# A change to a kernel

A Trainium2 kernel in Tile. Each change is traced through the code before it is run; then its result is given, and at the end why.

## The inputs

From the reference program:

~~~python
D_MODEL = 2048
BATCH = 1
SEQ = 256
DEPTH = 2
HEAD_DIM = 64
N_Q_HEADS = 16
N_KV_HEADS = 4
Q_PER_KV = N_Q_HEADS // N_KV_HEADS
ATTN_WIDTH = N_Q_HEADS * HEAD_DIM
KV_WIDTH = N_KV_HEADS * HEAD_DIM
WINDOW = 128
BLOCK = 128
ROPE_THETA = 10000.0
SGU_GROUPS = 8
SGU_GROUP_DIM = 128
SGU_WIDTH = SGU_GROUPS * SGU_GROUP_DIM
CHUNK = 128
N_BRANCHES = 2
D_FF = ((-(-8 * D_MODEL // 3) + 255) // 256) * 256
IN_WIDTH = ATTN_WIDTH + 2 * KV_WIDTH + 2 * SGU_WIDTH + N_BRANCHES * D_MODEL
EPS = 1e-6
kernel_name = "hybrid_gated_swa_sgu_block"
_drawn_inputs = setup_inputs
def setup_inputs(seed: int = 0) -> dict:
    key = jax.random.key(seed)
    ks = jax.random.split(key, 17)
    D = D_MODEL
    def nrm(k, shape, scale):
        return jax.random.normal(k, shape, jnp.float32) * scale
    return {
        "x": nrm(ks[0], (BATCH, SEQ, D), 1.0),
        "mix_norm": 1.0 + nrm(ks[1], (DEPTH, D), 0.02),
        "w_in": nrm(ks[2], (DEPTH, D, IN_WIDTH), D ** -0.5),
        "q_norm": 1.0 + nrm(ks[3], (DEPTH, HEAD_DIM), 0.02),
        "k_norm": 1.0 + nrm(ks[4], (DEPTH, HEAD_DIM), 0.02),
        "sinks": nrm(ks[5], (DEPTH, N_Q_HEADS), 0.5),
        "sgu_ln_g": 1.0 + nrm(ks[6], (DEPTH, SGU_WIDTH), 0.02),
        "sgu_ln_b": nrm(ks[7], (DEPTH, SGU_WIDTH), 0.02),
        "w_spatial": nrm(ks[8], (DEPTH, SGU_GROUPS, CHUNK, CHUNK), 0.5 * CHUNK ** -0.5),
        "b_spatial": 1.0 + nrm(ks[9], (DEPTH, SGU_GROUPS, CHUNK), 0.02),
        "w_attn_branch": nrm(ks[10], (DEPTH, ATTN_WIDTH, D), ATTN_WIDTH ** -0.5),
        "w_sgu_branch": nrm(ks[11], (DEPTH, SGU_WIDTH, D), SGU_WIDTH ** -0.5),
        "w_out": nrm(ks[12], (DEPTH, D, D), D ** -0.5),
        "ffn_norm": 1.0 + nrm(ks[13], (DEPTH, D), 0.02),
        "w_gate": nrm(ks[14], (DEPTH, D, D_FF), D ** -0.5),
        "w_up": nrm(ks[15], (DEPTH, D, D_FF), D ** -0.5),
        "w_down": nrm(ks[16], (DEPTH, D_FF, D), D_FF ** -0.5),
    }
def setup_inputs(seed=0):
    import zlib
    import numpy as np
    out = dict(_drawn_inputs(seed))
    spreads = {}
    factors = {'mix_norm': 4.044,
     'q_norm': 8.0,
     'k_norm': 8.0,
     'sinks': 197.044,
     'sgu_ln_g': 24.456,
     'sgu_ln_b': 24.146,
     'b_spatial': 5.525,
     'ffn_norm': 10.292}
    for name, (base, spread) in spreads.items():
        noise = np.random.default_rng([zlib.crc32(name.encode()), seed]).standard_normal(out[name].shape)
        drawn = base * np.exp(spread * noise) if base else spread * noise
        out[name] = __import__('jax').numpy.asarray(drawn.astype(out[name].dtype))
    for name, factor in factors.items():
        out[name] = (out[name] * factor).astype(out[name].dtype)
    return out
~~~

## The kernel

This version passes the check below. Parts that the changes do not touch are left out, as marked.

~~~python
from contextlib import ExitStack
import concourse.bass as bass
import concourse.tile as tile
from concourse import mybir
from concourse.masks import make_identity
from concourse._compat import with_exitstack
F32 = mybir.dt.float32
F32R = mybir.dt.float32r
AF = mybir.ActivationFunctionType
ALU = mybir.AluOpType
AX = mybir.AxisListType
P = 128
NT = 2
S = P * NT
D = 2048
DEPTH = 2
HD = 64
NQ = 16
NKV = 4
QW = NQ * HD
KVW = NKV * HD
G = 8
SW = G * P
FF = 5632
CW = 512
NCH = D // CW
EPS = 1e-6
B = 32
CW2 = 2 * CW
N_WARM = 8
N_RAW = 4
N_HIGH = 6
N_LOW = 5
N_BIG = 24
G_WAIT = 5
Q_FIRST = 15
Q_STEP = 4
LOAD_BY = (1, 1, 2, 3)
ROUNDS = ((0, 1, 2, 3), (4, 5, 6, 7), (8, 9, 10))
M_OUT, M_FFN, M_DOWN = 1, 1, 1
GELU_A = 0.044715
GELU_C = 0.7978845608028654
@with_exitstack
def hybrid_trunk(ctx: ExitStack, tc: tile.TileContext, x, mix_norm, w_in, q_norm, k_norm, sinks,
                 sgu_ln_g, sgu_ln_b, w_spatial, b_spatial, w_attn_branch, w_sgu_branch, w_out,
                 ffn_norm, w_gate, w_up, w_down, cosine, sine, out):
    nc = tc.nc
    const = ctx.enter_context(tc.tile_pool(name="const", bufs=1))
    lay = ctx.enter_context(tc.tile_pool(name="lay", bufs=1))
    big = ctx.enter_context(tc.tile_pool(name="big", bufs=N_BIG))
    wraw = ctx.enter_context(tc.tile_pool(name="wraw", bufs=N_RAW))
    wsum = ctx.enter_context(tc.tile_pool(name="wsum", bufs=1))
    whigh = ctx.enter_context(tc.tile_pool(name="whigh", bufs=N_HIGH))
    wlow = ctx.enter_context(tc.tile_pool(name="wlow", bufs=N_LOW))
    tmp = ctx.enter_context(tc.tile_pool(name="tmp", bufs=4))
    small = ctx.enter_context(tc.tile_pool(name="small", bufs=3))
    ps_acc = ctx.enter_context(tc.tile_pool(name="ps_acc", bufs=1, space=bass.MemoryType.PSUM))
    ps_at = ctx.enter_context(tc.tile_pool(name="ps_at", bufs=3, space=bass.MemoryType.PSUM))
# ... lines 59 to 62 left out
    def nm(s):
        uid[0] += 1
        return f"{s}_{uid[0]}"
    def slot(shape, dt=F32, name="s"):
        return big.tile(shape, dt, tag="s4", name=nm(name))
    def temp(shape=(P, CW), name="t"):
        return tmp.tile(list(shape), F32, tag="t2", name=nm(name))
    def tiny(n, name, bufs=None):
        return small.tile([P, n], F32, tag=f"{name}{n}", name=nm(name), bufs=bufs)
    O_KV, O_U, O_V, O_GATE = QW, QW + 2 * KVW, QW + 2 * KVW + SW, QW + 2 * KVW + 2 * SW
    NF = FF // CW
    PRODUCTS = ("11", "t1", "t2", "22", "t3", "21", "t4")
    class Job:
        def __init__(self, cols, units=None, m=0):
            self.cols = cols
            self.wide = cols[0].shape[1] == CW2
            self.pair = self.wide or len(cols) == 2
            self.units = units if units is not None else list(range(cols[0].shape[0] // CW))
            self.m = m
            self.steps = []
    jobs, loads, parts = [], [], []
    def load_of(job, u, h=None):
        ks = slice(u * CW, (u + 1) * CW) if h is None else slice(u * CW + h * 2 * P, u * CW + (h + 1) * 2 * P)
        loads.append((job, [c[ks, :].rearrange("(k p) n -> p k n", p=P) for c in job.cols]))
        return len(loads) - 1
    def add_job(cols, units=None, m=0):
        job = Job(cols, units, m)
        jobs.append(job)
        held = {}
        for u in job.units[:m]:
            held[u] = load_of(job, u, 0), load_of(job, u, 1)
        for i, name in enumerate(PRODUCTS if m else ()):
            for n, u in enumerate(job.units[:m]):
                a, b = held[u]
                v = {"11": (a, 0), "12": (a, 1), "21": (b, 0), "22": (b, 1), "new": (f"sum{len(jobs)}_{u}", 0)}
                dst, one, two = {"11": ("11", 0, 0), "22": ("22", 0, 0), "21": ("21", 0, 0),
                                 "t1": ("new", "12", "11"), "t2": ("11", "22", "new"),
                                 "t3": ("12", "22", "12"), "t4": ("new", "21", "11")}[name]
                parts.append((v[dst], one and (v[one], v[two]), b))
                job.steps.append((name, u, n == m - 1))
        for u in job.units[m:]:
            if not job.pair:
                a = load_of(job, u)
                for h in range(2):
                    parts.append(((a, h), None, a))
                    job.steps.append(("whole", u, (h, 0)))
            else:
                for h in range(2):
                    a = load_of(job, u, h)
                    for c in range(2):
                        parts.append(((a, c), None, a))
                        job.steps.append(("whole", u, (h, c)))
    for l in range(DEPTH):
        wl = w_in[l]
        for o in (0, None)[::-1 if l == 0 else 1]:
            add_job([wl[:, o:o + CW2] if o is not None else wl[:, O_KV:O_KV + CW]])
        for o in (O_V, O_U, O_GATE, O_GATE + CW2):
            add_job([wl[:, o:o + CW2]])
        for o in (0, CW2):
            add_job([w_attn_branch[l, :, o:o + CW2]])
        for o in (0, CW2):
            add_job([wl[:, O_GATE + D + o:O_GATE + D + o + CW2]])
            add_job([w_sgu_branch[l, :, o:o + CW2]])
        for o in (0, CW2):
            add_job([w_out[l, :, o:o + CW2]], m=M_OUT)
        for fs in ROUNDS:
            for f in fs[::2]:
                if f + 1 < NF:
                    for w in (w_gate, w_up):
                        add_job([w[l, :, f * CW:(f + 2) * CW]], m=M_FFN)
                else:
                    add_job([w[l, :, f * CW:(f + 1) * CW] for w in (w_gate, w_up)], m=M_FFN)
            for o in (0, CW2):
                add_job([w_down[l, :, o:o + CW2]], units=list(fs), m=M_DOWN)
    last_use = {}
    for i, (dst, total, newest) in enumerate(parts):
        for n in (dst[0], newest, *(w[0] for w in total or ())):
            last_use[n] = i
    class Stream:
        def __init__(self):
            self.raws, self.sums = [], {}
            self.highs, self.parts = [], []
            self.summed = 0
            self.at = 0
        def load(self):
            while len(self.raws) < len(loads):
                n = len(self.raws) - N_RAW
                if n >= 0 and last_use[n] >= len(self.parts):
                    return
                self.fetch()
        def fetch(self):
            job, srcs = loads[len(self.raws)]
            raw = wraw.tile([P, 2 * CW2], F32, tag="raw", name=nm("raw"))
# ... lines 156 to 172 left out
        def raw(self, at):
            n, j = at
            if isinstance(n, int):
                return self.raws[n][j]
            if n not in self.sums:
                self.sums[n] = wsum.tile([P, 2, CW], F32, tag="sum", name=nm("sum"))
            return self.sums[n]
        def pieces(self, i):
            return [slice(0, 1), slice(1, 2)] if i < 2 else [slice(0, 2)]
        def add(self):
            dst, total, _ = parts[self.summed]
            self.summed += 1
            if total:
                nc.vector.tensor_tensor(out=self.raw(dst), in0=self.raw(total[0]), in1=self.raw(total[1]),
                                        op=ALU.subtract)
        def high(self):
            i = len(self.highs)
            raw = self.raw(parts[i][0])
            hi = whigh.tile([P, 2, CW], F32R, tag="hi", name=nm("whi"))
            for k in self.pieces(i):
                nc.scalar.activation(hi[:, k, :], raw[:, k, :], AF.Copy)
            self.highs.append(hi)
        def low(self):
            i = len(self.parts)
            raw, hi = self.raw(parts[i][0]), self.highs[i]
            lo = wlow.tile([P, 2, CW], F32R, tag="lo", name=nm("wlo"))
            for k in self.pieces(i):
                nc.vector.tensor_tensor(out=lo[:, k, :], in0=raw[:, k, :], in1=hi[:, k, :].bitcast(F32),
                                        op=ALU.subtract)
            self.parts.append((hi, lo))
        def fill(self, upto):
            n = len(parts)
            while True:
                if len(self.highs) < min(upto + 1, n) and self.summed > len(self.highs):
                    self.high()
                elif len(self.parts) < min(upto, n) and len(self.highs) > len(self.parts):
                    self.low()
                elif self.summed < min(upto + 2, n):
                    self.add()
                else:
                    break
            self.load()
        def next(self):
            self.fill(self.at + min(N_LOW, 1 + self.at))
            self.at += 1
            return self.parts[self.at - 1]
    stream = Stream()
    steps = []
    slot_no = [0]
    coming = []
    def after(n, fn):
        steps.append((slot_no[0] + n, fn))
    def soon(fn):
        coming.append(fn)
    def flush():
        while coming:
            coming.pop(0)()
    def tick(n=1, first=None):
        slot_no[0] += n
        if first is not None:
            first()
        due = [s for s in steps if s[0] <= slot_no[0]]
        steps[:] = [s for s in steps if s[0] > slot_no[0]]
        for _, fn in sorted(due, key=lambda s: s[0]):
            fn()
    xs = const.tile([P, NT, D], F32, name="xs")
# ... lines 239 to 246 left out
    ident = const.tile([P, P], F32, name="ident")
# ... lines 248 to 250 left out
    table = const.tile([P, 1], F32, name="table")
    nc.scalar.activation(table, warm[:, :1], AF.Copy)
    pw_ = ps_at.tile([P, P], F32, tag="at", name="pwarm")
    for i in range(N_WARM):
        nc.tensor.matmul(pw_, warm, warm, start=True, stop=True)
    pf = ps_at.tile([P, CW], F32, tag="at", name="pf")
    nc.tensor.transpose(pf[:, :16], first_rows, ident[:16, :16])
    first_cols = const.tile([P, 16], F32, name="first_cols")
    nc.vector.tensor_copy(first_cols, pf[:, :16])
    neg_half = const.tile([P, 24], F32, name="neg_half")
    nc.gpsimd.memset(neg_half, -0.5)
    def bcast(dst, row):
        nc.gpsimd.dma_start(dst, row.unsqueeze(0).to_broadcast([P, row.shape[0]]))
    def rsqrt(dst, src, n):
        nc.gpsimd.tensor_tensor(out=dst, in0=src, in1=neg_half[:, :n], op=ALU.pow)
    banks = [0, 1, 2, 3, 4]
    job_no = [0]
    def acc(b):
        return ps_acc.tile([P, CW], F32, tag=f"acc{b}", name=nm("acc"))
    def three(ps, a, b, hi, lo, first, last):
        nc.tensor.matmul(ps, a, hi, start=first, stop=False, skip_group_check=True)
        nc.tensor.matmul(ps, a, lo, start=False, stop=False, skip_group_check=True)
        nc.tensor.matmul(ps, b, hi, start=False, stop=last, skip_group_check=True)
    def run(units, done):
        job = jobs[job_no[0]]
        job_no[0] += 1
        held = {}
        begun = set()
        n = 4 if job.pair else 2
        own = [acc(b) for b in banks[:n]]
        if job.m:
            a, e, x, y = own
            ps = [[x, y], [e, a]]
            banks[:] = [banks[4], banks[2], banks[3], banks[1], banks[0]]
            into = {"11": a, "t1": e, "t2": a, "22": e, "t3": a, "21": x, "t4": y}
            begun = {id(x), id(y)}
        else:
            ps = [own[2 * c:2 * c + 2] for c in range(n // 2)]
            banks[:] = banks[n:] + banks[:n]
        left = [sum(1 for s in job.steps if s[0] == "whole" and s[2][1] == c) for c in range(len(ps))]
        def kept(name, src):
            held[name] = temp(name=name)
            nc.scalar.activation(held[name], src, AF.Copy)
        for n, (name, u, at) in enumerate(job.steps):
            hi, lo = stream.next()
            flush()
            unit = units[u]
            if name != "whole":
                p = into[name]
                for k in range(2):
                    ah, al = unit.block(name, k)
                    three(p, ah, al, hi[:, k, :], lo[:, k, :], id(p) not in begun, at and k == 1)
                    begun.add(id(p))
                if at:
                    if name == "11":
                        nc.scalar.activation(x, a, AF.Copy)
                    elif name == "t1":
                        kept("p5", e)
                    elif name == "t2":
                        kept("u2", a)
                    elif name == "t3":
                        nc.scalar.activation(y, a, AF.Copy)
                    elif name == "t4":
                        nc.vector.tensor_tensor(out=e, in0=e, in1=held["u2"], op=ALU.add)
                        nc.vector.tensor_tensor(out=a, in0=a, in1=held["p5"], op=ALU.add)
                if n < len(job.steps) - 1:
                    tick(0.5)
                continue
            h, c = at
            left[c] -= 1
            for t in range(NT):
                p = ps[c][t]
                for kk in range(2):
                    k = 2 * h + kk
                    three(p, unit.hi[:, k, t * P:(t + 1) * P], unit.lo[:, k, t * P:(t + 1) * P], hi[:, kk, :], lo[:, kk, :],
                          id(p) not in begun, left[c] == 0 and kk == 1)
                    begun.add(id(p))
            tick(1, (lambda: done(c, ps[c])) if left[c] == 0 else None)
            if stream.at == len(parts):
                flush()
    class Unit:
        def __init__(self, sums):
            self.hi = slot([P, 4, S], F32R, "uh")
            self.lo = slot([P, 4, S], F32R, "ul")
            if sums:
                self.shi = slot([P, 4, 2, P], F32R, "sh")
                self.slo = slot([P, 4, 2, P], F32R, "sl")
        def block(self, name, k):
            if name in ("11", "21", "t4"):
                kk, t = {"11": (k, 0), "21": (2 + k, 0), "t4": (2 + k, 1)}[name]
                return tuple(w[:, kk, t * P:(t + 1) * P] for w in (self.hi, self.lo))
            i = {"t1": 0, "t2": 1, "t3": 2, "22": 3}[name]
            return self.shi[:, i, k, :], self.slo[:, i, k, :]
    def flat(v):
        return v.rearrange("p a b -> p (a b)") if len(v.shape) == 3 else v.rearrange("p a b c -> p (a b c)")
    def gathered(dst, src):
        blk = slot([P, 4, 4, NT, B], name="blk")
        for t in range(NT):
            nc.vector.transpose(blk[:, :, :, t, :].rearrange("p j k c -> p k j c"),
                                src[:, t, :].rearrange("p (k j c) -> p k j c", j=4, c=B))
        ov = dst.rearrange("p k (t i c) -> p i (k t) c", t=NT, c=B)
        for i in range(4):
            for j in range(4):
                nc.gpsimd.dma_start(ov[j * B:(j + 1) * B, i],
                                  blk[i * B:(i + 1) * B, j].rearrange("p k t c -> p (k t) c"))
    def transposed(units, c, src, scale=None, cols=None, on_pe=False, sums=False, at_once=False):
        unit = Unit(sums)
        def scaled(k):
            return (scale or 1.0) if cols is None else cols[:, k:k + 1]
        def highs(k0, n, src_t):
            step = n if cols is None else 1
            for k in range(0, n, step):
                nc.scalar.activation(unit.hi[:, k0 + k:k0 + k + step, :], src_t[:, k:k + step, :], AF.Copy,
                                     scale=scaled(k0 + k))
        def lows(k0, n, src_t):
            step = n if cols is None else 1
            for k in range(0, n, step):
                kk = slice(k0 + k, k0 + k + step)
                nc.vector.scalar_tensor_tensor(
                    out=flat(unit.lo[:, kk, :]), in0=flat(src_t[:, k:k + step, :]), scalar=scaled(k0 + k),
                    in1=flat(unit.hi[:, kk, :].bitcast(F32)), op0=ALU.mult, op1=ALU.subtract)
        def low(hi, lo, full):
            nc.vector.tensor_tensor(out=flat(lo), in0=flat(full), in1=flat(hi.bitcast(F32)), op=ALU.subtract)
        def ready():
            units[c] = unit
        def combined(f, n):
            s4 = slot([P, 4, 2, P], name="sums")
            a11, a12, a21, a22 = (f[:, 2 * h:2 * h + 2, t * P:(t + 1) * P] for t in range(2) for h in range(2))
            def first():
                for i, (p, q, op) in enumerate(((a21, a22, ALU.add), (s4[:, 0], a11, ALU.subtract),
                                                (a11, a21, ALU.subtract), (a12, s4[:, 1], ALU.subtract))):
                    nc.vector.tensor_tensor(out=s4[:, i], in0=p, in1=q, op=op)
                nc.scalar.activation(unit.hi, f, AF.Copy)
            def second():
                low(unit.hi, unit.lo, f)
                nc.scalar.activation(unit.shi, s4, AF.Copy)
            def third():
                low(unit.shi, unit.slo, s4)
                ready()
            for i, fn in enumerate((first, second, third)):
                after(n + i, fn)
        if on_pe:
            pts = []
            for b in range(2):
                pt = ps_at.tile([P, 2, S], F32, tag="at", name=nm("pt"))
                for kk in range(2):
                    k = 2 * b + kk
                    for t in range(NT):
                        nc.tensor.transpose(pt[:, kk, t * P:(t + 1) * P], src[:, t, k * P:(k + 1) * P], ident)
                highs(2 * b, 2, pt)
                pts.append(pt)
            def rest():
                for b in range(2):
                    lows(2 * b, 2, pts[b])
                ready()
            if at_once:
                rest()
            else:
                after(1, rest)
            return
        tt = slot([P, 4, S], name="tt")
        gathered(tt, src)
        if not sums:
            after(G_WAIT, lambda: highs(0, 4, tt))
            after(G_WAIT + 1, lambda: (lows(0, 2, tt[:, 0:2]), lows(2, 2, tt[:, 2:4]), ready()))
            return
        def scale_all():
            if cols is not None or scale is not None:
                for k in range(4) if cols is not None else (None,):
                    kk = slice(0, 4) if k is None else slice(k, k + 1)
                    nc.scalar.activation(tt[:, kk], tt[:, kk], AF.Copy, scale=scaled(k))
        after(G_WAIT, scale_all)
        combined(tt, G_WAIT + 1)
    class Norm:
        def __init__(self, cols):
            self.cols = cols
            self.ss = [tiny(NCH, f"ss{t}", 2) for t in range(NT)]
            self.units = [None] * NCH
        def squares(self, c):
            for t in range(NT):
                junk = temp(name="junk")
                nc.scalar.activation(junk, xs[:, t, c * CW:(c + 1) * CW], AF.Square,
                                     accum_out=self.ss[t][:, c:c + 1])
        def unit(self, c, on_pe=False, sums=False, at_once=False):
            transposed(self.units, c, xs[:, :, c * CW:(c + 1) * CW], cols=self.cols[:, 4 * c:4 * c + 4],
                       on_pe=on_pe, sums=sums, at_once=at_once)
        def finish(self):
            self.r, self.rh, self.rr = [], [], []
            for t in range(NT):
                v = tiny(1, f"var{t}", 2)
                nc.vector.tensor_reduce(out=v, in_=self.ss[t], axis=AX.X, op=ALU.add)
                nc.vector.tensor_scalar(out=v, in0=v, scalar1=1.0 / D, scalar2=EPS, op0=ALU.mult, op1=ALU.add)
                r_ = tiny(1, f"rstd{t}", 2)
                rsqrt(r_, v, 1)
                self.r.append(r_)
            def rest():
                for t in range(NT):
                    rh = tiny(1, f"rhalf{t}", 2)
                    nc.vector.tensor_scalar(out=rh, in0=self.r[t], scalar1=0.5, scalar2=None, op0=ALU.mult)
                    rr = tiny(1, f"rr{t}", 2)
                    nc.vector.tensor_tensor(out=rr, in0=self.r[t], in1=rh, op=ALU.mult)
                    self.rh.append(rh)
                    self.rr.append(rr)
            after(3, rest)
    norm = Norm(first_cols)
    norm.unit(0, True, at_once=True)
    after(1, lambda: norm.unit(1, True, at_once=True))
    after(3, lambda: norm.unit(2, True, at_once=True))
    after(5, lambda: norm.unit(3, True, at_once=True))
    for c in range(NCH):
        after(2 + c, lambda c=c: norm.squares(c))
    after(6, lambda: norm.finish())
    mask = const.tile([P, S], F32, name="mask")
    nc.gpsimd.memset(mask, 0.0)
    nc.gpsimd.affine_select(mask[:, :P], mask[:, :P], pattern=[[1, P]], base=0, channel_multiplier=-1,
                            compare_op=ALU.is_gt, fill=-1e30)
    nc.gpsimd.affine_select(mask[:, P:], mask[:, P:], pattern=[[-1, P]], base=0, channel_multiplier=1,
                            compare_op=ALU.is_ge, fill=-1e30)
    cs = const.tile([P, NT, HD // 2], F32, name="cs")
    sn = const.tile([P, NT, HD // 2], F32, name="sn")
    nc.gpsimd.dma_start(cs, cosine.rearrange("(t p) h -> p t h", p=P))
    nc.gpsimd.dma_start(sn, sine.rearrange("(t p) h -> p t h", p=P))
    NB = DEPTH * D // P
    NV = 2 * NB + DEPTH * G
    vrows = slot([NV, P], name="vrows")
    nc.gpsimd.dma_start(vrows[:NB, :], mix_norm.rearrange("l (k p) -> (l k) p", p=P))
    nc.gpsimd.dma_start(vrows[NB:2 * NB, :], ffn_norm.rearrange("l (k p) -> (l k) p", p=P))
    nc.gpsimd.dma_start(vrows[2 * NB:, :], b_spatial.rearrange("l g i -> (l g) i"))
    vcols = const.tile([P, NV], F32, name="vcols")
    def mix_cols(l):
        return vcols[:, l * 16:(l + 1) * 16]
    def ffn_cols(l):
        return vcols[:, NB + l * 16:NB + (l + 1) * 16]
    def columns():
        pv = ps_at.tile([P, CW], F32, tag="at", name="pv")
        nc.tensor.transpose(pv[:, :NV], vrows, ident[:NV, :NV])
        nc.vector.tensor_copy(vcols, pv[:, :NV])
    after(11, columns)
    H2 = HD // 2
    class Layer:
        def __init__(self, l):
            self.l = l
            self.wr = [None] * 2
            self.gn = lay.tile([P, 2, HD], F32, tag="gn", name=f"gn{l}")
            bcast(self.gn[:, 0, :], q_norm[l])
            bcast(self.gn[:, 1, :], k_norm[l])
            self.snk = lay.tile([P, NQ], F32, tag="snk", name=f"snk{l}")
            bcast(self.snk, sinks[l])
# ... lines 499 to 513 left out
        def tables(self):
            l, gn = self.l, self.gn
            self.nsnk = lay.tile([P, NQ], F32, tag="nsnk", name=f"nsnk{l}")
# ... lines 517 to 519 left out
            for i in range(2):
                ca = lay.tile([P, NT, 2, H2], F32, tag=f"ca{i}", name=f"ca{l}_{i}")
                sa = lay.tile([P, NT, 2, H2], F32, tag=f"sa{i}", name=f"sa{l}_{i}")
# ... lines 523 to 531 left out
        def spatial(self):
            self.wsT = slot([P, G, P], name="wsT")
            for b in range(2):
                pw = ps_at.tile([P, 4, P], F32, tag="at", name=nm("pw"))
                for g in range(4):
                    nc.tensor.transpose(pw[:, g, :], self.wr[b][:, g, :], ident)
                nc.vector.tensor_copy(self.wsT[:, 4 * b:4 * b + 4, :], pw)
    layer = [None] * DEPTH
    def prepare(l):
        layer[l] = pl = Layer(l)
        after(6, pl.tables)
    def parameters(pl):
        for n, i in ((13, 2), (17, 3), (21, 0), (25, 1)):
            after(n, lambda i=i: pl.fetch(i, nc.sync))
        after(34, pl.spatial)
    class Attention:
        def __init__(self, pl):
            self.pl = pl
            self.qT = [None] * 2
            self.att = [None] * 2
            self.attT = [None] * 2
            self.live = {}
        def rotate(self, src, n, rope, outs, late, then):
            ca, sa = rope
            v3 = src.rearrange("p t (n d) -> p t n d", d=HD)
            sq = slot([P, NT, n, HD], name="sq")
            rq = tiny(NT * n, "rq")
            def squares():
                nc.scalar.activation(sq.rearrange("p t n d -> p t (n d)"), src, AF.Square)
            def norms():
                ssq = tiny(NT * n, "ssq")
                nc.vector.tensor_reduce(out=ssq, in_=sq.rearrange("p t n d -> p (t n) d"), axis=AX.X, op=ALU.add)
                nc.vector.tensor_scalar(out=ssq, in0=ssq, scalar1=1.0 / HD, scalar2=EPS, op0=ALU.mult, op1=ALU.add)
                rsqrt(rq, ssq, NT * n)
            def scaled():
                nc.vector.tensor_tensor(
                    out=v3, in0=v3, op=ALU.mult,
                    in1=rq.rearrange("p (t n) -> p t n", n=n).unsqueeze(3).to_broadcast([P, NT, n, HD]))
            def swapped():
                for hf in range(2):
                    nc.vector.tensor_tensor(
                        out=sq[:, :, :, hf * H2:(hf + 1) * H2], in0=v3[:, :, :, (1 - hf) * H2:(2 - hf) * H2],
                        in1=sa[:, :, hf, :].unsqueeze(2).to_broadcast([P, NT, n, H2]), op=ALU.mult)
            def straight():
                nc.vector.tensor_tensor(
                    out=v3, in0=v3, op=ALU.mult,
                    in1=ca.rearrange("p t a h -> p t (a h)").unsqueeze(2).to_broadcast([P, NT, n, HD]))
            def joined():
                for o in (outs or [v3]):
                    nc.vector.tensor_tensor(out=o, in0=v3, in1=sq, op=ALU.add)
            for i, step in enumerate((squares, norms, None, None, scaled, swapped, straight, joined)):
                if step is not None:
                    after(1 + i + late, step)
            after(9 + late, then)
        def keys(self, kv):
            self.kv = kv
            kd = slot([P, NT, NKV, 2, HD], name="kd")
            self.kT = slot([P, NKV, S], name="kT")
            self.rotate(kv[:, :, :KVW], NKV, self.pl.rope[1], [kd[:, :, :, j, :] for j in range(2)], 0,
                        lambda: gathered(self.kT, kd.rearrange("p t n a d -> p t (n a d)")))
        def queries(self, c, q):
            self.qT[c] = slot([P, 4, S], name="qT")
            self.att[c] = slot([P, NT, CW], name="att")
            self.rotate(q, NQ // 2, self.pl.rope[0], None, 3 * c, lambda: gathered(self.qT[c], q))
        def begin(self):
            n = Q_FIRST
            for c in range(2):
                for t in range(NT):
                    for g in (2 * c, 2 * c + 1):
                        after(n, lambda t=t, g=g: self.scores(t, g))
                        n += Q_STEP
                after(n + 7, lambda c=c: transposed(self.attT, c, self.att[c]))
        def scores(self, t, g):
            nk = P * (t + 1)
            mk = mask[:, P:] if t == 0 else mask
            snk, nsnk = self.pl.snk, self.pl.nsnk
            pr = slot([P, 2, 2, S], name="pr")
            pr4 = pr.rearrange("p i j k -> p (i j) k")
            nm_, es, den, rd = (tiny(4, w) for w in ("negm", "es", "den", "rd"))
            pss = []
            for j in range(2):
                pscore = ps_at.tile([P, 2, S], F32, tag="at", name=nm("psc"))
                for i in range(2):
                    pair = 2 * g + i
                    nc.tensor.matmul(pscore[:, i, :nk],
                                     self.qT[pair // 4][j * HD:(j + 1) * HD, pair % 4, t * P:(t + 1) * P],
                                     self.kT[j * HD:(j + 1) * HD, g, :nk], start=True, stop=True)
                pss.append(pscore)
            def masked():
                for j in range(2):
                    nc.vector.tensor_tensor(out=pr[:, :, j, :nk], in0=pss[j][:, :, :nk],
                                            in1=mk.unsqueeze(1).to_broadcast([P, 2, nk]), op=ALU.add)
                mx = tiny(4, "mx")
                nc.vector.tensor_reduce(out=mx, in_=pr4[:, :, :nk], axis=AX.X, op=ALU.max)
                nc.vector.scalar_tensor_tensor(out=nm_, in0=mx, scalar=-1.0, in1=nsnk[:, 4 * g:4 * g + 4],
                                               op0=ALU.mult, op1=ALU.min)
                nc.vector.tensor_tensor(out=es, in0=nm_, in1=snk[:, 4 * g:4 * g + 4], op=ALU.add)
            def exps():
                nc.scalar.activation(es, es, AF.Exp)
                for h in range(4):
                    nc.scalar.activation(pr4[:, h, :nk], pr4[:, h, :nk], AF.Exp, bias=nm_[:, h:h + 1],
                                         accum_out=den[:, h:h + 1])
            def inverse():
                nc.vector.tensor_tensor(out=den, in0=den, in1=es, op=ALU.add)
                nc.vector.reciprocal(out=rd, in_=den)
            pT = []
            def weights():
                for kb in range(t + 1):
                    pt = ps_at.tile([P, 4, P], F32, tag="at", name=nm("ppt"))
                    for h in range(4):
                        nc.tensor.transpose(pt[:, h, :], pr4[:, h, kb * P:(kb + 1) * P], ident)
                    pT_ = temp((P, 4, P), "pT")
                    nc.scalar.activation(pT_, pt, AF.Copy)
                    pT.append(pT_)
            po = [None]
            def values():
                po[0] = p = ps_at.tile([P, 4, HD], F32, tag="at", name=nm("po"))
                for h in range(4):
                    for kb in range(t + 1):
                        nc.tensor.matmul(p[:, h, :], pT[kb][:, h, :],
                                         self.kv[:, kb, KVW + g * HD:KVW + (g + 1) * HD],
                                         start=kb == 0, stop=kb == t)
            def weighted():
                o = (g % 2) * 256
                nc.vector.tensor_tensor(out=self.att[g // 2][:, t, o:o + 256].rearrange("p (h d) -> p h d", d=HD),
                                        in0=po[0], in1=rd.unsqueeze(2).to_broadcast([P, 4, HD]), op=ALU.mult)
            for n, step in ((1, masked), (2, exps), (4, inverse), (6, weights), (9, values), (10, weighted)):
                after(n, step)
    class Spatial:
        def __init__(self, pl, nrm):
            self.pl, self.nrm = pl, nrm
            self.vt, self.sguT = [None] * 2, [None] * 2
        def gelu(self, ps, dst):
            sq = slot([P, NT, CW], name="sq")
            for t in range(NT):
                nc.scalar.activation(sq[:, t, :], ps[t], AF.Square, scale=self.nrm.r[t])
            def halved():
                for t in range(NT):
                    nc.vector.tensor_scalar(out=dst[:, t, :], in0=ps[t], scalar1=self.nrm.rh[t], scalar2=None,
                                            op0=ALU.mult)
            def inner():
                nc.vector.scalar_tensor_tensor(out=flat(sq), in0=flat(sq), scalar=1.0 / GELU_A, in1=flat(dst),
                                               op0=ALU.add, op1=ALU.mult)
            def tanh():
                nc.scalar.activation(sq, sq, AF.Tanh, scale=2.0 * GELU_C * GELU_A)
            def outer():
                nc.vector.scalar_tensor_tensor(out=flat(dst), in0=flat(sq), scalar=1.0, in1=flat(dst),
                                               op0=ALU.add, op1=ALU.mult)
            soon(halved)
            for i, fn in enumerate((inner, tanh, outer)):
                after(1 + i, fn)
        def v(self, c, ps):
            self.vt[c] = vt = slot([P, NT, CW], name="v")
            self.gelu(ps, vt)
            for t in range(NT):
                after(4 + 3 * t + 6 * c, lambda t=t: self.center(c, t))
        def center(self, c, t):
            vt = self.vt[c]
# ... lines 690 to 695 left out
            ve = tiny(4, "ve")
            nc.vector.tensor_scalar(out=ve, in0=mv2[:, :, 1], scalar1=EPS, scalar2=None, op0=ALU.add)
            rv = tiny(4, "rv")
            rsqrt(rv, ve, 4)
            def normed():
                for g in range(4):
                    nc.vector.tensor_scalar(out=vt[:, t, g * P:(g + 1) * P], in0=vt[:, t, g * P:(g + 1) * P],
                                            scalar1=mv[:, 2 * g:2 * g + 1], scalar2=rv[:, g:g + 1],
                                            op0=ALU.subtract, op1=ALU.mult)
                sl = slice(c * CW, (c + 1) * CW)
                nc.vector.tensor_tensor(out=vt[:, t, :], in0=vt[:, t, :], in1=self.pl.lng[:, sl], op=ALU.mult)
                nc.vector.tensor_tensor(out=vt[:, t, :], in0=vt[:, t, :], in1=self.pl.lnb[:, sl], op=ALU.add)
            after(2, normed)
        def u(self, c, ps):
            ut = slot([P, NT, CW], name="u")
            self.gelu(ps, ut)
            for b in range(2):
                after(12 + 3 * b + 6 * c, lambda b=b: self.mix(c, b, ut))
            after(19 + 6 * c, lambda: transposed(self.sguT, c, ut))
        def mix(self, c, b, ut):
            pg = ps_at.tile([P, 2, NT, P], F32, tag="at", name=nm("psg"))
            for i in range(2):
                g = 4 * c + 2 * b + i
                o = (2 * b + i) * P
                nc.tensor.matmul(pg[:, i], self.pl.wsT[:, g, :], self.vt[c][:, :, o:o + P], start=True, stop=True)
            def gated():
                for i in range(2):
                    g = 4 * c + 2 * b + i
                    o = (2 * b + i) * P
                    u = ut[:, :, o:o + P]
                    bc = 2 * NB + G * self.pl.l + g
                    nc.vector.scalar_tensor_tensor(out=u, in0=pg[:, i], scalar=vcols[:, bc:bc + 1], in1=u,
                                                   op0=ALU.add, op1=ALU.mult)
            after(1, gated)
    def residual(units, nxt, sums, out_at=None):
        for j in range(0, NCH, 2):
            def done(c, ps, j=j):
                o = j + c
                soon(lambda: added(o, ps))
                if nxt is not None:
                    after(1, lambda: nxt.unit(o, on_pe=o == 2, sums=sums and o == 0))
                    after(2, lambda: nxt.squares(o))
                    if o == NCH - 1:
                        after(4, lambda: nxt.finish())
            def added(o, ps):
                for t in range(NT):
                    n = 2 if out_at is not None and o == NCH - 1 else 1
                    w = CW // n
                    for i in range(n):
                        sl = slice(o * CW + i * w, o * CW + (i + 1) * w)
                        nc.vector.tensor_tensor(out=xs[:, t, sl], in0=ps[t][:, i * w:(i + 1) * w], in1=xs[:, t, sl],
                                                op=ALU.add)
                        if out_at is not None:
                            eng = nc.sync if i == 0 else nc.scalar
                            eng.dma_start(out_at[0, t * P:(t + 1) * P, sl], xs[:, t, sl])
            run(units, done)
    prepare(0)
    for l in range(DEPTH):
        pl = layer[l]
        parameters(pl)
        kv = slot([P, NT, CW], name="kv")
        qs = [slot([P, NT, CW], name="q") for _ in range(2)]
        att, spa = Attention(pl), Spatial(pl, norm)
        def scaled_into(dst, ps):
            for t in range(NT):
                nc.vector.tensor_scalar(out=dst[:, t, :], in0=ps[t], scalar1=norm.r[t], scalar2=None, op0=ALU.mult)
        def kv_done(c, ps):
            soon(lambda: scaled_into(kv, ps))
            att.keys(kv)
            if l:
                att.begin()
        def q_done(c, ps):
            soon(lambda: scaled_into(qs[c], ps))
            att.queries(c, qs[c])
            if c == 1 and not l:
                att.begin()
        for done in (kv_done, q_done)[::-1 if l else 1]:
            run(norm.units, done)
        run(norm.units, spa.v)
        run(norm.units, spa.u)
        ga, gb, mT = [None] * NCH, [None] * NCH, [None] * NCH
        def gate(dst, j):
            def done(c, ps):
                dst[j + c] = slot([P, NT, CW], name="gate")
                for t in range(NT):
                    nc.scalar.activation(dst[j + c][:, t, :], ps[t], AF.Tanh, scale=norm.rh[t])
            run(norm.units, done)
        def branch(dst, j, units, then=None):
            def done(c, ps):
                d = dst[j + c]
                def gated():
                    for t in range(NT):
                        nc.vector.scalar_tensor_tensor(out=d[:, t, :], in0=d[:, t, :], scalar=1.0, in1=ps[t],
                                                       op0=ALU.add, op1=ALU.mult)
                        if then is not None:
                            then(j + c, t)
                soon(gated)
                if then is not None:
                    after(1, lambda: transposed(mT, j + c, ga[j + c], scale=0.5, on_pe=j + c == 2,
                                                sums=M_OUT and j + c == 0))
            run(units, done)
        def merge(j, t):
            nc.vector.tensor_tensor(out=ga[j][:, t, :], in0=ga[j][:, t, :], in1=gb[j][:, t, :], op=ALU.add)
        for j in (0, 2):
            gate(ga, j)
        for j in (0, 2):
            branch(ga, j, att.attT)
        for j in (0, 2):
            gate(gb, j)
            branch(gb, j, spa.sguT, merge)
        norm = Norm(ffn_cols(l))
        residual(mT, norm, M_FFN)
        nxt = Norm(mix_cols(l + 1)) if l + 1 < DEPTH else None
        for i, fs in enumerate(ROUNDS):
            hid, hT = {}, {}
            def gate_done(f, ps):
                hid[f] = a = slot([P, NT, CW], name="hid")
                for t in range(NT):
                    nc.scalar.activation(a[:, t, :], ps[t], AF.Tanh, scale=norm.rh[t])
                def gated():
                    for t in range(NT):
                        th = a[:, t, :]
                        nc.vector.scalar_tensor_tensor(out=th, in0=th, scalar=1.0, in1=ps[t], op0=ALU.add, op1=ALU.mult)
                soon(gated)
            def up_done(f, ps):
                a = hid[f]
                def upped():
                    for t in range(NT):
                        nc.vector.scalar_tensor_tensor(out=a[:, t, :], in0=ps[t], scalar=norm.rr[t], in1=a[:, t, :],
                                                       op0=ALU.mult, op1=ALU.mult)
                soon(upped)
                after(1, lambda: transposed(hT, f, a, on_pe=f == fs[2], sums=f in fs[:M_DOWN]))
            for f in fs[::2]:
                if f + 1 < NF:
                    run(norm.units, lambda c, ps: gate_done(f + c, ps))
                    run(norm.units, lambda c, ps: up_done(f + c, ps))
                else:
                    run(norm.units, lambda c, ps: (gate_done, up_done)[c](f, ps))
            if i == len(ROUNDS) - 1:
                if nxt is not None:
                    prepare(l + 1)
                residual(hT, nxt, False, out if nxt is None else None)
            else:
                residual(hT, None, False)
        norm = nxt
_INS = ['x', 'mix_norm', 'w_in', 'q_norm', 'k_norm', 'sinks', 'sgu_ln_g', 'sgu_ln_b', 'w_spatial', 'b_spatial',
        'w_attn_branch', 'w_sgu_branch', 'w_out', 'ffn_norm', 'w_gate', 'w_up', 'w_down']
_OUTS = [((1, S, D), 'float32')]
def kernel(**inputs):
    import numpy as _np
    import concourse.bacc as _bacc
    import concourse.tile as _tile
    from concourse import mybir as _mybir
    from concourse.bass_utils import run_bass_kernel_spmd as _run
    nc = _bacc.Bacc("TRN2", target_bir_lowering=False, num_devices=1)
    arrays, args = {}, []
    def give(name, a):
        arrays[f"in_{name}_dram"] = a
        args.append(nc.dram_tensor(f"in_{name}_dram", a.shape, _mybir.dt.from_np(a.dtype), kind="ExternalInput").ap())
# ... lines 855 to 861 left out
    for i, (shape, dtype) in enumerate(_OUTS):
        dt = _mybir.dt.from_np(_np.dtype(dtype))
        args.append(nc.dram_tensor(f"out_{i}_dram", shape, dt, kind="ExternalOutput").ap())
# ... lines 865 to 869 left out
~~~

## The check

Each version is built for the chip and then run in the instruction-level simulator with its race detector on. The run must end, and the outputs must be finite and agree with the reference within bounds. A version can fail by a data race, a semaphore race, a deadlock, NaN or inf, wrong values, a read of memory that it has not written, or a refusal by the build. The simulator fills memory that was never written with NaN and refuses most reads of bytes that still belong to an earlier tile. Tile gives a tile its slot at its first write; tiles of one tag take their slots in the order in which the code first writes them, while other ready work may be reordered; a deadlock over slots is found when the kernel is built.

## Change 1, to the kernel above

~~~diff
--- before.py
+++ after.py
@@ -32,12 +32,13 @@
 N_HIGH = 6
 N_LOW = 5
 N_BIG = 24
-G_WAIT = 5
+G_BUSY, G_LAND = 3.5, 1.5
 Q_FIRST = 15
 Q_STEP = 4
-LOAD_BY = (1, 1, 2, 3)
+LOAD_BY = (1, 2, 3, 4)
 ROUNDS = ((0, 1, 2, 3), (4, 5, 6, 7), (8, 9, 10))
 M_OUT, M_FFN, M_DOWN = 1, 1, 1
+M_GATE, M_ATT, M_SGU = (0, 0, 1, 1), (0, 0), (0, 0)
 GELU_A = 0.044715
 GELU_C = 0.7978845608028654
 @with_exitstack
@@ -116,13 +117,13 @@
         wl = w_in[l]
         for o in (0, None)[::-1 if l == 0 else 1]:
             add_job([wl[:, o:o + CW2] if o is not None else wl[:, O_KV:O_KV + CW]])
-        for o in (O_V, O_U, O_GATE, O_GATE + CW2):
-            add_job([wl[:, o:o + CW2]])
-        for o in (0, CW2):
-            add_job([w_attn_branch[l, :, o:o + CW2]])
-        for o in (0, CW2):
-            add_job([wl[:, O_GATE + D + o:O_GATE + D + o + CW2]])
-            add_job([w_sgu_branch[l, :, o:o + CW2]])
+        for o, m in ((O_V, 0), (O_U, 0), (O_GATE, M_GATE[0]), (O_GATE + CW2, M_GATE[1])):
+            add_job([wl[:, o:o + CW2]], m=m)
+        for i, o in enumerate((0, CW2)):
+            add_job([w_attn_branch[l, :, o:o + CW2]], m=M_ATT[i])
+        for i, o in enumerate((0, CW2)):
+            add_job([wl[:, O_GATE + D + o:O_GATE + D + o + CW2]], m=M_GATE[2 + i])
+            add_job([w_sgu_branch[l, :, o:o + CW2]], m=M_SGU[i])
         for o in (0, CW2):
             add_job([w_out[l, :, o:o + CW2]], m=M_OUT)
         for fs in ROUNDS:
@@ -333,8 +334,10 @@
             self.hi = slot([P, 4, S], F32R, "uh")
             self.lo = slot([P, 4, S], F32R, "ul")
             if sums:
-                self.shi = slot([P, 4, 2, P], F32R, "sh")
-                self.slo = slot([P, 4, 2, P], F32R, "sl")
+                self.more()
+        def more(self):
+            self.shi = slot([P, 4, 2, P], F32R, "sh")
+            self.slo = slot([P, 4, 2, P], F32R, "sl")
         def block(self, name, k):
             if name in ("11", "21", "t4"):
                 kk, t = {"11": (k, 0), "21": (2 + k, 0), "t4": (2 + k, 1)}[name]
@@ -343,6 +346,7 @@
             return self.shi[:, i, k, :], self.slo[:, i, k, :]
     def flat(v):
         return v.rearrange("p a b -> p (a b)") if len(v.shape) == 3 else v.rearrange("p a b c -> p (a b c)")
+    gather_end = [0]
     def gathered(dst, src):
         blk = slot([P, 4, 4, NT, B], name="blk")
         for t in range(NT):
@@ -353,6 +357,29 @@
             for j in range(4):
                 nc.gpsimd.dma_start(ov[j * B:(j + 1) * B, i],
                                   blk[i * B:(i + 1) * B, j].rearrange("p k t c -> p (k t) c"))
+        gather_end[0] = max(gather_end[0], slot_no[0]) + G_BUSY
+        return gather_end[0] + G_LAND - slot_no[0]
+    def combine(unit, f, n, then=None):
+        s4 = slot([P, 4, 2, P], name="sums")
+        a11, a12, a21, a22 = (f[:, 2 * h:2 * h + 2, t * P:(t + 1) * P] for t in range(2) for h in range(2))
+        def low(hi, lo, full):
+            nc.vector.tensor_tensor(out=flat(lo), in0=flat(full), in1=flat(hi.bitcast(F32)), op=ALU.subtract)
+        def first():
+            for i, (p, q, op) in enumerate(((a21, a22, ALU.add), (s4[:, 0], a11, ALU.subtract),
+                                            (a11, a21, ALU.subtract), (a12, s4[:, 1], ALU.subtract))):
+                nc.vector.tensor_tensor(out=s4[:, i], in0=p, in1=q, op=op)
+            if then is not None:
+                nc.scalar.activation(unit.hi, f, AF.Copy)
+        def second():
+            if then is not None:
+                low(unit.hi, unit.lo, f)
+            nc.scalar.activation(unit.shi, s4, AF.Copy)
+        def third():
+            low(unit.shi, unit.slo, s4)
+            if then is not None:
+                then()
+        for i, fn in enumerate((first, second, third)):
+            after(n + i, fn)
     def transposed(units, c, src, scale=None, cols=None, on_pe=False, sums=False, at_once=False):
         unit = Unit(sums)
         def scaled(k):
@@ -369,26 +396,8 @@
                 nc.vector.scalar_tensor_tensor(
                     out=flat(unit.lo[:, kk, :]), in0=flat(src_t[:, k:k + step, :]), scalar=scaled(k0 + k),
                     in1=flat(unit.hi[:, kk, :].bitcast(F32)), op0=ALU.mult, op1=ALU.subtract)
-        def low(hi, lo, full):
-            nc.vector.tensor_tensor(out=flat(lo), in0=flat(full), in1=flat(hi.bitcast(F32)), op=ALU.subtract)
         def ready():
             units[c] = unit
-        def combined(f, n):
-            s4 = slot([P, 4, 2, P], name="sums")
-            a11, a12, a21, a22 = (f[:, 2 * h:2 * h + 2, t * P:(t + 1) * P] for t in range(2) for h in range(2))
-            def first():
-                for i, (p, q, op) in enumerate(((a21, a22, ALU.add), (s4[:, 0], a11, ALU.subtract),
-                                                (a11, a21, ALU.subtract), (a12, s4[:, 1], ALU.subtract))):
-                    nc.vector.tensor_tensor(out=s4[:, i], in0=p, in1=q, op=op)
-                nc.scalar.activation(unit.hi, f, AF.Copy)
-            def second():
-                low(unit.hi, unit.lo, f)
-                nc.scalar.activation(unit.shi, s4, AF.Copy)
-            def third():
-                low(unit.shi, unit.slo, s4)
-                ready()
-            for i, fn in enumerate((first, second, third)):
-                after(n + i, fn)
         if on_pe:
             pts = []
             for b in range(2):
@@ -409,23 +418,29 @@
                 after(1, rest)
             return
         tt = slot([P, 4, S], name="tt")
-        gathered(tt, src)
+        n = gathered(tt, src)
         if not sums:
-            after(G_WAIT, lambda: highs(0, 4, tt))
-            after(G_WAIT + 1, lambda: (lows(0, 2, tt[:, 0:2]), lows(2, 2, tt[:, 2:4]), ready()))
+            after(n, lambda: highs(0, 4, tt))
+            after(n + 1, lambda: (lows(0, 2, tt[:, 0:2]), lows(2, 2, tt[:, 2:4]), ready()))
             return
         def scale_all():
             if cols is not None or scale is not None:
                 for k in range(4) if cols is not None else (None,):
                     kk = slice(0, 4) if k is None else slice(k, k + 1)
                     nc.scalar.activation(tt[:, kk], tt[:, kk], AF.Copy, scale=scaled(k))
-        after(G_WAIT, scale_all)
-        combined(tt, G_WAIT + 1)
+        after(n, scale_all)
+        combine(unit, tt, n + 1, ready)
     class Norm:
         def __init__(self, cols):
             self.cols = cols
             self.ss = [tiny(NCH, f"ss{t}", 2) for t in range(NT)]
             self.units = [None] * NCH
+        def add_sums(self, c):
+            f = slot([P, 4, S], name="full")
+            unit = self.units[c]
+            nc.vector.tensor_tensor(out=flat(f), in0=flat(unit.hi.bitcast(F32)), in1=flat(unit.lo.bitcast(F32)), op=ALU.add)
+            unit.more()
+            combine(unit, f, 1)
         def squares(self, c):
             for t in range(NT):
                 junk = temp(name="junk")
@@ -600,7 +615,7 @@
                     for g in (2 * c, 2 * c + 1):
                         after(n, lambda t=t, g=g: self.scores(t, g))
                         n += Q_STEP
-                after(n + 7, lambda c=c: transposed(self.attT, c, self.att[c]))
+                after(n + 7, lambda c=c: transposed(self.attT, c, self.att[c], sums=c == 0 and sum(M_ATT)))
         def scores(self, t, g):
             nk = P * (t + 1)
             mk = mask[:, P:] if t == 0 else mask
@@ -711,7 +726,7 @@
             self.gelu(ps, ut)
             for b in range(2):
                 after(12 + 3 * b + 6 * c, lambda b=b: self.mix(c, b, ut))
-            after(19 + 6 * c, lambda: transposed(self.sguT, c, ut))
+            after(19 + 6 * c, lambda: transposed(self.sguT, c, ut, sums=c == 0 and sum(M_SGU)))
         def mix(self, c, b, ut):
             pg = ps_at.tile([P, 2, NT, P], F32, tag="at", name=nm("psg"))
             for i in range(2):
@@ -733,7 +748,7 @@
                 o = j + c
                 soon(lambda: added(o, ps))
                 if nxt is not None:
-                    after(1, lambda: nxt.unit(o, on_pe=o == 2, sums=sums and o == 0))
+                    after(2 if o == 2 else 1, lambda: nxt.unit(o, on_pe=o == 2, sums=sums and o == 0))
                     after(2, lambda: nxt.squares(o))
                     if o == NCH - 1:
                         after(4, lambda: nxt.finish())
@@ -791,13 +806,15 @@
                             then(j + c, t)
                 soon(gated)
                 if then is not None:
-                    after(1, lambda: transposed(mT, j + c, ga[j + c], scale=0.5, on_pe=j + c == 2,
+                    after(2 if j + c == 2 else 1,
+                          lambda: transposed(mT, j + c, ga[j + c], scale=0.5, on_pe=j + c == 2,
                                                 sums=M_OUT and j + c == 0))
             run(units, done)
         def merge(j, t):
             nc.vector.tensor_tensor(out=ga[j][:, t, :], in0=ga[j][:, t, :], in1=gb[j][:, t, :], op=ALU.add)
         for j in (0, 2):
             gate(ga, j)
+        after(2, lambda nrm=norm: nrm.add_sums(0))
         for j in (0, 2):
             branch(ga, j, att.attT)
         for j in (0, 2):
@@ -824,7 +841,7 @@
                         nc.vector.scalar_tensor_tensor(out=a[:, t, :], in0=ps[t], scalar=norm.rr[t], in1=a[:, t, :],
                                                        op0=ALU.mult, op1=ALU.mult)
                 soon(upped)
-                after(1, lambda: transposed(hT, f, a, on_pe=f == fs[2], sums=f in fs[:M_DOWN]))
+                after(2 if f == fs[2] else 1, lambda: transposed(hT, f, a, on_pe=f == fs[2], sums=f in fs[:M_DOWN]))
             for f in fs[::2]:
                 if f + 1 < NF:
                     run(norm.units, lambda c, ps: gate_done(f + c, ps))
~~~

### Trace

1. Diff, hunk by hunk.
 - Constants: `G_WAIT` is replaced by `G_BUSY, G_LAND = 3.5, 1.5`. `LOAD_BY` becomes (1, 2, 3, 4). `M_GATE`, `M_ATT` and `M_SGU` are added.
 - Job list: only `M_GATE[2]` and `M_GATE[3]` are 1, so the two gb gate jobs become seven-product jobs (raw, sum, hi and lo rings).
 - `Unit.more` creates `shi` and `slo` late (tag s4).
 - `gathered` returns a wait from `gather_end`. `combine` is lifted out of `transposed`.
 - `Norm.add_sums`: new s4 tiles `full`, `sums`, `sh`, `sl`.
 - `sums=` arguments for attT and sguT. PE transposes for index 2 move from `after(1` to `after(2`.
 - `after(2, lambda nrm=norm: nrm.add_sums(0))` follows the ga gates.

2. Job order. The list gives ga gates, attention branches, then gate, sgu branch, gate, sgu branch. The calls are `gate(ga, j)` twice, `branch(ga, ...)` twice, then `gate(gb, j)` and `branch(gb, ...)` alternating. Both `m` values fall on gb gates, so weights and products match.

3. Could a unit still be `None` when `run` reaches `units[u]`, now that gathers can report more than 5? Slots in layer 0: kv 0–8, q 8–24, v 24–40, u 40–56, ga gates 56–72 and 72–88. The branch jobs have 1024 rows, so two units and 8 slots each: 88–96 and 96–104.
 - Gathers run at 17, 32, 36, 62 (attT0), 74 (sguT0), 78 (attT1) and 81 (sguT1).
 - At 78 the previous end is 77.5, so n = 5 and ready is 84. At 81 the end is 81.5, so it becomes 85, n = 5.5, and ready at 87.5 runs at 88.
 - attT1 is needed at 92 and sguT after 119. Both are in time.

4. Same question for mT. gb gate 0 takes 7 × 0.5 + 12 = 15.5 slots: 104–119.5. Its branch ends at 127.5, the second gate at 143, the second branch at 151.
 - mT0 gathers at 127.5, with `ready` at 135.5. mT1 gathers at 128.5: end 134.5, n = 7.5, ready 137.
 - mT2 goes through the PE at 152, ready 153. mT3 gathers at 152, ready 158.
 - The w_out job starts at 151, uses unit 0 until 154.5, unit 1 from 154.5, unit 2 from 158.5, unit 3 from 162.5. None is late.

5. Residual and FFN. The w_out jobs end at 166.5 and 182. Norm units 0 and 1 are ready at 174.5 and 176, unit 2 at 184, unit 3 at 189; the FFN job asks for them at 182, 185.5, 189.5 and 193.5. A full round repeats the w_out pattern.
 - The short round ends its f=10 job at E; f=10 is transposed at E+2 and ready at E+3. The down job wants it at E+7.5.
 - The next layer's norm: unit 1 ready at E+21, unit 2 at E+25, unit 3 at E+30, wanted at E+27, E+31 and E+35. `finish` completes at E+30, before the q result at E+38. In layer 1 the gathers are at F+24, F+28 and F+33 (F = E+23), all before the first scores at F+39. Missing entries are ruled out.

6. `add_sums` content. It is queued at 88 and runs at 90; `nrm=norm` binds the mix norm before `norm = Norm(ffn_cols(l))`. `units[0]` exists, built without sums.
 - `f` is written as `hi + lo`, the scaled activation up to the rounding of lo.
 - `combine(unit, f, 1)` with `then` None: slot 91 writes the four `sums`, 92 writes `shi`, 93 writes `slo`. Neither `hi` nor `lo` is rewritten, so the running readers are safe.
 - The first matmul reader is `unit.block("t1", k)` in the gb gate at 104. Writers precede it in code order, and Tile draws the dependencies.
 - All operands are SBUF from partition 0 with flattened size 1024. Legal for VectorE and ScalarE.

7. Can the s4 ring of 24 lock up? Live at 90: norm units 8, attT 4, sguT 4, ga 4, which is 20. kv, qT and kT have their last reads in the last scores chain, by 77. v and wsT die at the last `mix` at 77, u1 at 81. The last sgu `tt` dies at 88.
 - Slot 90 adds `full`: 21. Slot 91 adds `sums`: 22, then `full` dies: 21. Slot 92 adds `sh`: 22. Slot 93 adds `sl`: 23, then `sums` dies: 22.
 - Peak 23 of 24, each release resting only on earlier instructions. `lng`, `lnb` and `wr` come from lines left out; their printed readers end by about 55, so even as s4 tiles they would be gone.

8. Later s4 load. At 104 attT's 4 go: 18. gb0 and gb1 bring 20 by 119.5. At 127.5 a blk and a tt come while gb0 and soon ga0 go: about 21. After the seven products at 131, `shi`, `slo` and unit 0's hi and lo are dead, since later steps use units 1–3 only. By 143: norm at most 6, sguT 4, ga 2, mT 6, gb 2, so at most 20. The longer life of mT1's tt fits. In FFN at 245: norm 10, hT 6, hid 2, plus uh, blk and tt stay near 20. Layer 1 repeats the 23.

9. Product job banks. With banks [p0..p4], a=p0 is the bank left free; e, x, y are the previous job's first three. `flush()` runs before the first matmul, so the last `gated` read of the branch precedes reuse. Afterwards banks are [p4, x, y, e, a], so the following branch starts in the free bank.
 - Is the ScalarE seed in x and y added to? The Trainium skill's PSUM page says ScalarE writes leave the written bits alone and a matmul without the first flag adds where the bit is set. x and y were each fully covered, 128 × 512, by the previous group, so their bits are set; the `first_mm` matmuls into a and e clear other banks only.
 - `a` and `e` start with `id(p) not in begun` true and then accumulate; `t4` adds u2 and p5 on VectorE before the whole-unit steps, where bits are set too.

10. `done` for the gate reads x and y by `AF.Tanh` while PE writes e and a: separate banks. These reads are traced before the next job's matmuls.

11. Weight rings. A product job holds two raws until `t4`, leaving two for look-ahead; branch-to-product (`w_sgu_branch` to `w_out`) and product-to-plain (`w_down` to next q) crossings already have the same part sequences: plain parts take one load per two, products two loads per seven. `last_use` covers all of `dst`, `total` and `newest`. wsum's one buffer is renewed only when the next product job first writes.
 - `temp` with 4 buffers: p5 and u2 live only within slots 104–107.5 and 127.5–131. No pT or junk is written there: scores ended by 77 and squares start after 165. Closed by those times.

12. Arithmetic of the product identity with K halves and two token tiles is the one used by w_out and FFN jobs; `combine` keeps its four sums in the same order. Splitting to hi and lo keeps three matmuls per product, so rounding stays near the earlier level. `c == 0 and sum(M_ATT)` is 0, so attT and sguT keep plain units.

13. `LOAD_BY` is read in a part left out. Whether 4 suits it cannot be settled from the printed lines; the verdict does not rest on it.

14. Weighing. No missing unit, no early read, no ring overflow was found. The riskiest new access is the late `sh`/`sl` allocation with 23 of 24 s4 slots in use; it is closed by `full` dying in `first` at slot 91 and by all matmul readers coming from 104 on. The forecast is a pass, with the unseen use of `LOAD_BY` as the remaining doubt.

Verdict before the run: it passes the check (chance of passing: 87 in 100).

### Result

The version passed the check. It also gave the right result on a Trainium2 chip.

## Why change 1 passed

A near version deadlocked:

~~~text
DeadlockException: Deadlock detected!
Tile gate_484_2609 (needed by I-2610, InstActivation from kernel.py::797) is waiting for a slot of tag 's4' of pool 'big' (bufs=24); all of that tag's slots are held by gate_403_2161, gate_406_2184, gate_481_2590, sh_162_927, sh_350_1887, sh_430_2267, sl_163_928, sl_351_1888, sl_431_2268, tt_467_2478, uh_22_211, uh_348_1885, uh_38_280, uh_428_2265, uh_453_2395, uh_56_352, uh_9_143, ul_10_144, ul_23_212, ul_349_1886, ul_39_281, ul_429_2266, ul_454_2396, ul_57_353.
[cut]
~~~

From that version to this one:

~~~diff
--- before.py
+++ after.py
@@ -39,5 +39,5 @@
 ROUNDS = ((0, 1, 2, 3), (4, 5, 6, 7), (8, 9, 10))
 M_OUT, M_FFN, M_DOWN = 1, 1, 1
-M_GATE, M_ATT, M_SGU = (0, 1, 1, 1), (1, 0), (1, 0)
+M_GATE, M_ATT, M_SGU = (0, 0, 1, 1), (0, 0), (0, 0)
 GELU_A = 0.044715
 GELU_C = 0.7978845608028654
@@ -476,5 +476,4 @@
         after(2 + c, lambda c=c: norm.squares(c))
     after(6, lambda: norm.finish())
-    after(30, lambda: norm.add_sums(0))
     mask = const.tile([P, S], F32, name="mask")
     nc.gpsimd.memset(mask, 0.0)
@@ -816,4 +815,5 @@
         for j in (0, 2):
             gate(ga, j)
+        after(2, lambda nrm=norm: nrm.add_sums(0))
         for j in (0, 2):
             branch(ga, j, att.attT)
@@ -852,5 +852,5 @@
                 if nxt is not None:
                     prepare(l + 1)
-                residual(hT, nxt, sum(M_GATE), out if nxt is None else None)
+                residual(hT, nxt, False, out if nxt is None else None)
             else:
                 residual(hT, None, False)
~~~

The tight place is tag `s4`, with `N_BIG = 24` slots. A `Unit` built with sums holds two more tiles, `sh` and `sl`, until its product job reads them. The version keeps these few and late: `M_ATT, M_SGU = (0, 0), (0, 0)` makes `c == 0 and sum(M_ATT)` zero, and `after(2, lambda nrm=norm: nrm.add_sums(0))` comes only after both `gate(ga, j)` runs.

The near version had `(0, 1, 1, 1), (1, 0), (1, 0)` and `after(30, lambda: norm.add_sums(0))`. Its message lists 24 holders: seven `uh` and seven `ul`, three `sh` and three `sl`, three gates, and `tt_467`. The `sh`/`sl` pairs are likely those of mix-norm unit 0, attT 0 and sguT 0. `gate_484`, likely the fourth ga tile, finds no slot. Every holder has a reader written later; `tt_467`, likely sguT 1's, needs new `uh` and `ul` tiles that come behind the gate in the tag's order. In this kernel those readers wait, directly or through other engines, for work behind the gate, so no slot frees.

Here those six tiles do not exist at that point. When the last ga gate is written at slot 88, the count is 20: norm 8, attT 4, sguT 0's 2, one `tt`, one `uh`, four gates. The later `full`, `sums`, `sh`, `sl` reach 23. The tag-order rule comes from the check, the near version's holders from the message, and this version's counts from the code.

The trace in hindsight. The forecast was right, and step 7 decided it: 20 live at slot 90 and a peak of 23 recount correctly. Step 6's "All operands are SBUF from partition 0 with flattened size 1024" is false: each of the four `s4[:, i]` operations covers 2 × 128 = 256 elements per partition; the operands stay legal. Step 11's "p5 and u2 live only within slots 104–107.5 and 127.5–131" is false: `kept` also runs in w_out and FFN product jobs, such as w_out at 151–154.5 and 166.5–170, where `junk` is written from 167.5. Step 13 rested on left-out lines; the pass and the chip run settle `LOAD_BY`.

To carry over. When a change gives units extra tiles from a shared slot tag, count the tag's live tiles at each later first write, and check that some holder's last reader does not itself wait, directly or through other engines, for the waiting write, a tile first written behind it or other work held behind it.
